# A change to a kernel

A Trainium2 kernel in raw Bass. Each change is traced through the code before it is run; then its result is given, and at the end why.

## The inputs

From the reference program:

~~~python
D_MODEL = 1024
BATCH = 1
SEQ = 512
DEPTH = 1
N_META = 16
D_MIX = 2 * D_MODEL
D_SSD = D_MIX // 2
SSD_HEAD_DIM = 64
SSD_HEADS = D_SSD // SSD_HEAD_DIM
SSD_GROUPS = 2
SSD_HEADS_PER_GROUP = SSD_HEADS // SSD_GROUPS
SSD_STATE = 128
SSD_CONV = 4
SSD_CHUNK = 256
D_XBC = D_SSD + 2 * SSD_GROUPS * SSD_STATE
D_S5 = D_MIX - D_SSD
S5_GROUP_WIDTH = 16
S5_GROUPS = D_S5 // S5_GROUP_WIDTH
S5_STATE = 64
D_FF = 4 * D_MODEL
D_IN_PROJ = D_SSD + D_XBC + SSD_HEADS + D_S5
NORM_EPS = 1e-5
DT_MIN = 0.001
DT_MAX = 0.1
_first_inputs = first_inputs
_narrow_inputs = first_inputs
DEPTH_2 = 2
CTX_LEN = 256
GRID_W = 64
CONV_DIM = 512
CONV_K = 31
NA_HEADS = 8
HEAD_DIM = 64
NA_DIM = NA_HEADS * HEAD_DIM
NA_KH_MAX = 8
NA_KW = 16
ROPE_THETA = 10000.0
FFN_DIM = 2816
FFN_CONV_K = 3
N_BRANCH = 2
EPS = 1e-6
GLU_END = 2 * CONV_DIM
QKV_END = GLU_END + 3 * NA_DIM
IN_DIM = QKV_END + N_BRANCH * D_MODEL
_drawn_inputs = setup_inputs
def setup_inputs(seed=0):
    out = dict(first_inputs(seed))
    for name, value in second_inputs(seed + 1).items():
        if name != "x":
            out[name + "_2"] = value
    return out
def setup_inputs(seed=0):
    import zlib
    import numpy as np
    out = dict(_drawn_inputs(seed))
    spreads = {}
    factors = {'lam_re': 6.675,
     'ctx_2': 2.748,
     'norm1_g_2': 8.0,
     'conv_dw_b_2': 8.0,
     'conv_ln_g_2': 8.0,
     'conv_ln_b_2': 8.0,
     'na_rpb_2': 8.0,
     'norm2_g_2': 6.392,
     'ffn_dw_b_2': 6.896,
     'final_norm_g_2': 2.837}
    for name, (base, spread) in spreads.items():
        noise = np.random.default_rng([zlib.crc32(name.encode()), seed]).standard_normal(out[name].shape)
        drawn = base * np.exp(spread * noise) if base else spread * noise
        out[name] = jnp.asarray(drawn.astype(out[name].dtype))
    for name, factor in factors.items():
        out[name] = (out[name] * factor).astype(out[name].dtype)
    return out
~~~

## The kernel

This version passes the check below. Parts that the changes do not touch are left out, as marked.

~~~python
import math
import numpy as np
import concourse.bass as bass
import concourse.mybir as mybir
from concourse.alu_op_type import AluOpType as ALU
F32 = mybir.dt.float32
F32R = mybir.dt.float32r
ACT = mybir.ActivationFunctionType
AX = mybir.AxisListType
P = 128
DM = 1024
NT = DM // P
# ... lines 13 to 21 left out
LB = 8
NB = TM // LB
# ... lines 24 to 31 left out
CHUNKS2 = [(0, 8), (8, 8), (16, 6)]
GW, GH = 64, 8
NEG = -1e30
ROUND = 12582912.0
TWO_PI_HI, TWO_PI_LO = 6.28125, 2 * math.pi - 6.28125
R = 4
CREDIT = 4
# ... lines 39 to 44 stand in the diff
MIX = {2: (4, 0), 3: (5, 1)}
VEC = {}
def vec_layout():
    at = 0
    for name, n in ([("g_mix", 8), ("cw0", 12), ("cw1", 12), ("cw2", 12), ("cw3", 12), ("cb", 12),
                     ("dtb", 1), ("alog", 1), ("dskip", 8), ("g_ssd", 8), ("b_glu", 16), ("g_s5", 8),
                     ("g_mlp", 8), ("g_final", 8), ("gf2", 8), ("c", 16), ("eps5", 1), ("eps6", 1), ("halfpi", 1), ("one", 1)]
# ... lines 52 to 60 left out
class Steps:
    def __init__(self, sem, names, first=0):
        self.sem, self.names, self.n = sem, names, len(names)
        self.first, self.taken = first, 0
    def part(self, passes):
# ... lines 66 to 68 left out
    def credit(self, eng):
        eng.nop().then_inc(self.sem, CREDIT * self.n)
    def past(self, step, i=0, back=0):
        return (i + (self.first + CREDIT - back)) * self.n + self.names.index(step) + 1
def build(nc, A, out):
    base, K = 16640, 1024
    def at(name, shape, offset, dt=F32):
        assert base + offset + int(np.prod(shape[1:])) * 4 <= 229368, name
        return nc.alloc_sbuf_tensor_at(name, shape, dt, offset=base + offset, align_bytes=4)
    def sem(name):
        return nc.alloc_semaphore(name)
    def steps(name, *names):
        s = Steps(sem(name), names)
        every_steps.append(s)
        return s
    every_steps = []
    wraw = at("wraw", [P, R, 8, P], 0)
    whi = at("whi", [P, R, 8, P], 16 * K, F32R)
    wlo = at("wlo", [P, R, 8, P], 32 * K, F32R)
    O_H, O_HC, O_X = 48 * K, 64 * K, 72 * K
    res = at("res", [P, NT, SEQ], O_H)
    resc = at("resc", [P, NT, CTX], O_HC)
# ... lines 91 to 94 left out
    O_HL = O_HH + 16 * K
    hhi = at("hhi", [P, NT, SEQ], O_HH, F32R)
    hlo = at("hlo", [P, NT, SEQ], O_HL, F32R)
    O_C = O_HL + 16 * K
# ... lines 99 to 101 left out
    O_M = O_V + NVEC * 4
    mod = at("mod", [P, 2, 48, 2], O_M)
    cs = at("cs", [P, 8, 2], O_M + 768)
    gm = at("gm", [P, 2, 2, 8, 2], O_M + 832)
    O_KC = O_M + 832 + 256
    kctx = at("kctx", [P, 4, CTX], O_KC)
    vctx = at("vctx", [P, 2, CONV], O_KC + 4 * K)
    SC = O_KC + 8 * K
    ps = nc.alloc_psum_tensor("ps", [P, 8, 512], F32)
# ... lines 111 to 118 left out
    def col(name, k=0):
        return vec[:, bass.ds(VEC[name][0] + k, 1)]
    def colr(name, n, k=0):
        return vec[:, VEC[name][0] + k:VEC[name][0] + k + n]
    landed = [sem(f"w_landed{s}") for s in range(R)]
    hi_done = [sem(f"w_hi{s}") for s in range(R)]
    lo_done = [sem(f"w_lo{s}") for s in range(R)]
    unit_done = [sem(f"unit_done{s}") for s in range(R)]
    acc_free = [sem(f"acc_free{s}") for s in range(R)]
    s_in = sem("inputs_landed")
    s_cst = sem("const_landed")
# ... lines 130 to 135 stand in the diff
        else:
            with eng.Fori(0, n) as i:
                body(i)
    def acc(s, T):
        return ps[:, 2 * s, 0:T] if T <= 512 else ps[:, 2 * s:2 * s + 2, 0:HALF]
    def flat(ap, T):
        return ap if T <= 512 else ap.rearrange("p (a b) -> p a b", a=2)
    def split_hi(act, g, i=0, rb=0):
# ... lines 144 to 150 stand in the diff
        if g >= N_UNITS:
            return
        s, rnd = slot(g, i, rb)
        pool.wait_ge(hi_done[s], rnd + 1)
        pool.tensor_tensor(wlo[:, s], wraw[:, s], whi[:, s].bitcast(F32), ALU.subtract).then_inc(lo_done[s], 1)
    def pool_units(pool, U, n, per=4):
        def body(i):
            for j in range(per):
                split_lo(pool, U + j + R, i, per // R)
        loop(pool, n, body)
    def act_units(act, U, n, per=4):
        def body(i):
            for j in range(per):
                split_hi(act, U + j + R, i, per // R)
# ... lines 165 to 171 stand in the diff
        for kt in range(nk):
            if ready is not None:
                ready(kt)
            first, end = kt == 0, kt == nk - 1
            if dual:
                parts = [(s + R * (kt // 4), 0, T)]
                first, end = kt % 4 == 0, kt % 4 == 3
# ... lines 179 to 183 left out
        last.then_inc(unit_done[s], 1)
    def read_out(g, i=0, rb=0, back=0):
        return slot(g, i, rb)[1] + 2 - back
    def all_freed(eng, U):
        for s in range(R):
            eng.wait_ge(acc_free[s], (U - 1 - s) // R + 2 if U > s else 1)
    NS = SC + 32 * K
# ... lines 191 to 194 left out
    n_sq, n_acc, n_sum, n_root, n_t, n_hi, n_lo, n_fin = (
        steps("norm_square", "sq"), steps("norm_squares_added", "acc"), steps("norm_sum", "sum"),
        steps("norm_root", "root"), steps("norm_scaled", "t"), steps("norm_hi", "hi"),
        steps("norm_lo", "lo"), steps("norm_in_place", "fin"))
    def norm_act(act, n, src, T, eps, ready=None, split=True, shift=None, dst=None):
        for kt in range(NT):
# ... lines 201 to 224 left out
        for kt in range(NT):
# ... lines 226 to 246 left out
        for kt in range(NT):
# ... lines 248 to 268 left out
    uT = at("uT", [P, NT, TM], SC)
    xbc = at("xbc", [P, XBC_TILES, NCH * CHUNK], SC + 4 * NT * TM)
# ... lines 271 to 277 left out
    s_conv = steps("conv", "conv")
    s_cz = sem("conv_pads_zero")
    s_dta, s_dtd = steps("dt_scalar", "exp", "ln"), steps("dt_vector", "absneg", "dt")
    s_xbc = steps("xbc_ready", "x")
    def proj_pe(pe):
# ... lines 283 to 285 left out
        for kt in range(NT):
# ... lines 287 to 290 left out
        loop_u(U_Z, 2, SEQ, N_META)
    def proj_act(act):
        def u_body(i):
            for j in range(4):
                s, rnd = slot(U_U + j, i, 1)
                act.wait_ge(unit_done[s], rnd + 2)
# ... lines 297 to 299 left out
        s, rnd = slot(U_DT)
        act.wait_ge(unit_done[s], rnd + 2)
# ... lines 302 to 309 left out
        def x_body(i):
            for j in range(4):
                m = i * 4 + j
                s, rnd = slot(U_XBC + j, i, 1)
                act.wait_ge(unit_done[s], rnd + 2)
# ... lines 315 to 320 left out
        def z_body(i):
            for j in range(4):
                s, rnd = slot(U_Z + j, i, 1)
                act.wait_ge(unit_done[s], rnd + 2)
                act.activation(zs[:, i * 4 + j], acc(s, SEQ), ACT.Silu).then_inc(acc_free[s], 1)
                split_hi(act, U_Z + j + R, i, 1)
        loop(act, 2, z_body)
    def proj_dve(dve):
# ... lines 329 to 343 left out
        def body(i):
            for j in range(4):
                m = i * 4 + j
                dve.wait_ge(acc_free[(U_XBC + j) % R], read_out(U_XBC + j, i, 1))
                dve.wait_ge(s_xbc.sem, s_xbc.past("x", m, 2))
                o = cac[:, j % 2]
                dve.tensor_scalar(o, cin[:, j % 2, 0:TM], col("cw0", m), col("cb", m), ALU.mult, ALU.add)
                for k in range(1, 4):
                    dve.drain()
                    ins = dve.scalar_tensor_tensor(o, cin[:, j % 2, k:k + TM], col(f"cw{k}", m), o, ALU.mult, ALU.add)
# ... lines 354 to 380 stand in the diff
                g = colr(f"n{k + 1}{l}", 8).unsqueeze(2).to_broadcast([P, 8, 2])
                dve.tensor_scalar(gm[:, l, k], mod[:, l, off:off + 8], 1.0, None, ALU.add)
                dve.drain()
                ins = dve.tensor_tensor(gm[:, l, k], gm[:, l, k], g, ALU.mult)
        ins.then_inc(s_ad, 1)
    Y = at("Y", [P, NT, NCH * CHUNK], O_HC)
    XS = O_X + 12288
    xc = at("xc", [P, XBC_TILES, CHUNK], XS)
    xdt = at("xdt", [P, 16, HEAD], XS + 6144)
    xe = at("xe", [P, 16, HEAD], XS + 10240)
    btok = at("btok", [P, 2, STATE], XS + 14336)
    cbm = at("cbm", [P, 2, CHUNK], XS + 15360)
    st = at("st", [P, 16, HEAD], XS + 16384)
    wd = at("wd", [P, 16, CHUNK], O_H)
    ce = at("ce", [P, 16, CHUNK], O_H + 8 * K)
    eb = at("eb", [P, 16, CHUNK], O_HH)
    d_v = steps("ssd_vector", "xc", "bt", "xdt", "dl", "xe", "wm", "yo", "state")
    d_p = steps("ssd_tensor", "xt", "bt", "bc", "y", "st")
    d_a = steps("ssd_scalar", "e", "w", "dte")
# ... lines 400 to 405 stand in the diff
            for m in range(8):
                last = pe.transpose(ps[:, m // 4, (m % 4) * P:(m % 4 + 1) * P], xc[:, m], ident)
            last.then_inc(d_p.sem, 1)
            for g in range(2):
                pe.transpose(ps[:, 2, g * P:(g + 1) * P], xc[:, 8 + g], ident)
            for k in range(2):
                pe.transpose(ps[:, 2, 256 + 16 * k:272 + 16 * k], ads[:, k], ident[0:16, 0:16])
            for g in range(2):
                last = pe.matmul(ps[:, 3, g * P:(g + 1) * P], xc[:, 8 + g], xc[:, 10 + g], start=True, stop=True)
            last.then_inc(d_p.sem, 1)
            for h in range(16):
                last = pe.matmul(bc[:, h], ident[0:16, h:h + 1].to_broadcast([16, P]), ads[:, 0], start=True, stop=True)
            last.then_inc(d_p.sem, 1)
            pe.wait_ge(d_v.sem, d_v.past("wm", c))
            pe.wait_ge(d_g.sem, d_g.past("ce", c))
            for h in range(16):
                o = ps[64 * (h % 2):64 * (h % 2) + 64, h // 8, (h // 2 % 4) * P:(h // 2 % 4 + 1) * P]
                pe.matmul(o, xdt[:, h], wd[:, h], start=True, stop=False)
                last = pe.matmul(o, st[:, h], ce[:, h], start=False, stop=True)
            last.then_inc(d_p.sem, 1)
            for g in range(2):
                last = pe.matmul(ps[:, 2 + g], btok[:, g], xe[:, 8 * g:8 * g + 8].rearrange("p a b -> p (a b)"),
                                 start=True, stop=True)
            last.then_inc(d_p.sem, 1)
        loop(pe, NCH, body)
    def ssd_act(act):
        def body(c):
            act.wait_ge(d_p.sem, d_p.past("bc", c))
            act.wait_ge(d_v.sem, d_v.past("state", c, 1))
            act.activation(eb[:, :], bc, ACT.Exp).then_inc(d_a.sem, 1)
            act.wait_ge(d_v.sem, d_v.past("dl", c))
            act.activation(wd[:, :], wd[:, :], ACT.Exp).then_inc(d_a.sem, 1)
            act.activation(dte[:, :], dte[:, :], ACT.Exp).then_inc(d_a.sem, 1)
        loop(act, NCH, body)
    def ssd_pool(pool):
        def body(c):
            pool.wait_ge(d_a.sem, d_a.past("e", c))
            pool.wait_ge(d_v.sem, d_v.past("xc", c))
            pool.wait_ge(d_p.sem, d_p.past("y", c, 1))
            for g in range(2):
                h = slice(8 * g, 8 * g + 8)
                ins = pool.tensor_tensor(ce[:, h], eb[:, h], xc[:, 10 + g].unsqueeze(1).to_broadcast([P, 8, CHUNK]), ALU.mult)
# ... lines 448 to 453 stand in the diff
            t = bass.ds(c * CHUNK, CHUNK)
            dve.wait_ge(d_p.sem, d_p.past("y", c, 1))
            dve.wait_ge(d_g.sem, d_g.past("ce", c, 1))
            dve.tensor_copy(ads[:, :], ad[:, :, t])
            dve.tensor_copy(xc[:, :], xbc[:, :, t]).then_inc(d_v.sem, 1)
            dve.drain()
            dve.wait_ge(d_p.sem, d_p.past("bt", c))
# ... lines 461 to 491 left out
        all_freed(dve, U_OUT1)
        dve.tensor_tensor(Y[:, :, CHUNK:], Y[:, :, CHUNK:], zs[:, :], ALU.mult).then_inc(s_yg.sem, 1)
        dve.drain()
    s_yg = steps("ssd_gated", "gated")
# ... lines 496 to 501 left out
    def add_dve(dve, U, n, dst, T, gate=None):
        def body(i):
            for j in range(4):
                s, rnd = slot(U + j, i, 1)
                dve.wait_ge(unit_done[s], rnd + 2)
                m = i * 4 + j
                d = dst[:, m, 0:T]
                if gate is None:
                    ins = dve.tensor_tensor(d, d, ps[:, s, 0:T], ALU.add)
                else:
                    ins = dve.scalar_tensor_tensor(d, ps[:, s, 0:T], gate(m), d, ALU.mult, ALU.add)
                ins.then_inc(acc_free[s], 1)
        loop(dve, n, body)
        dve.drain()
    Z1, Z2, ZB = O_HC, SC + 4 * NT * TM, O_KC
# ... lines 517 to 519 left out
    bat = at("bat", [P, 2, 4, P], Z1 + 30208)
# ... lines 521 to 525 left out
    u2 = at("u2", [P, 8, LB, 16], Z2 + 2112)
    u3 = at("u3", [P, 8, NB], Z2 + 6208)
# ... lines 528 to 533 left out
    ka = at("ka", [16, 8, LB, 16], Z2 + 20320)
    bc5 = at("bc5", [P, 4, NPAIR, 16], Z2 + 24416)
    d5 = at("d5", [16, S5_G], Z2 + 32608)
    dd = at("dd", [16, 8, 16], Z2 + 32864)
    yg = at("yg", [P, SEQ], Z2 + 11488)
    y2 = at("y2", [P, LB, 8, 16], Z2 + 2112)
    assert Z2 + 33376 + base <= 229368
# ... lines 541 to 547 stand in the diff
    LR, LI, LS, X1, X8, TH, NN, RR, CN, SN, MG, M8, DEN, AM, CR, CI, Q1, Q2 = range(18)
    E8 = 18
    def q(k):
        return pm[:, k]
    def tt(dve, o, a, b, op):
        dve.tensor_tensor(o, a, b, op)
        dve.drain()
# ... lines 555 to 571 left out
    def s5_param_dve(dve):
        dve.wait_ge(s_5in, 48)
        s, rnd = slot(U_OUT1 + 7)
        dve.wait_ge(unit_done[s], rnd + 2)
# ... lines 576 to 640 left out
    def s5_dve(dve):
        def body(i):
            pr = bass.ds(i * 4, 4)
            dve.drain()
            dve.wait_ge(f_p.sem, f_p.past("yt", i, 1))
# ... lines 646 to 665 left out
            ins.then_inc(f_v.sem, 1)
            dve.drain()
            dve.wait_ge(f_p.sem, f_p.past("u2", i))
            dve.tensor_copy(u2[0:NB].rearrange("p g k h -> p k g h"),
                                    ps[0:NB, 4:6].rearrange("p a (k g h) -> p (a k) g h", k=4, g=8)).then_inc(f_v.sem, 1)
            dve.wait_ge(f_p.sem, f_p.past("k", i))
            dve.wait_ge(f_d, (i + 1) * 128)
            dve.tensor_tensor(dd[:, :], ident[0:16, 0:16].unsqueeze(1).to_broadcast([16, 8, 16]),
                              d5[:, bass.ds(i * 8, 8)].unsqueeze(2).to_broadcast([16, 8, 16]), ALU.mult)
            dve.tensor_copy(ka[:, :], ps[0:16, 2:4].rearrange("p a (g k h) -> p (a g) k h", g=4, k=8))
            dve.drain()
            dve.tensor_tensor(ka[:, :, 0], ka[:, :, 0], dd[:, :], ALU.add).then_inc(f_v.sem, 1)
# ... lines 678 to 680 left out
            dve.wait_ge(f_p.sem, f_p.past("w", i))
# ... lines 682 to 687 left out
            dve.tensor_tensor(td, wr, ei, ALU.mult).then_inc(f_v.sem, 1)
# ... lines 689 to 700 left out
            dve.drain()
            n = NB - 1
            dve.tensor_tensor(spv[:, 0, :, 1:], ta[:, :, 0:n], tb[:, :, 0:n], ALU.subtract)
            dve.tensor_tensor(spv[:, 1, :, 1:], tc[:, :, 0:n], td[:, :, 0:n], ALU.add).then_inc(f_v.sem, 1)
            dve.drain()
            dve.wait_ge(f_p.sem, f_p.past("y", i))
            dve.tensor_copy(y2[0:NB].rearrange("p k g h -> p g k h"),
# ... lines 708 to 713 stand in the diff
        pe.wait_ge(s_m0, 1)
        all_freed(pe, U_GLU)
        def body(i):
            pe.wait_ge(f_a.sem, f_a.past("us", i))
            pe.wait_ge(f_v.sem, f_v.past("rot", i, 1))
            for k in range(LB):
                kk = LB - 1 - k
                last = pe.transpose(ps[0:NB, 4 + kk // 4, (kk % 4) * P:(kk % 4 + 1) * P], us[:, k::LB], ident)
            last.then_inc(f_p.sem, 1)
            pe.wait_ge(f_v.sem, f_v.past("ba", i))
# ... lines 724 to 727 left out
            last.then_inc(f_p.sem, 1)
            pe.wait_ge(f_v.sem, f_v.past("ka", i, 1))
# ... lines 730 to 734 left out
            last.then_inc(f_p.sem, 1)
            pe.wait_ge(f_v.sem, f_v.past("u2s", i))
            pe.wait_ge(f_v.sem, f_v.past("y2s", i, 1))
            for g in range(8):
                last = pe.transpose(ps[:, 6 + g // 4, (g % 4) * NB:(g % 4 + 1) * NB],
                                    u2[0:NB, g].rearrange("p k h -> p (k h)"), ident[0:NB, 0:NB])
            last.then_inc(f_p.sem, 1)
            pe.wait_ge(f_a.sem, f_a.past("u3", i))
            for p in range(4):
                for r in range(2):
                    for g in range(2):
# ... lines 746 to 751 stand in the diff
                o = ps[0:NB, 6 + p // 2, (p % 2) * 256:(p % 2 + 1) * 256]
                for r in range(2):
                    pe.matmul(o, spv[:, r, p], cab[:, r, p, :, 1:9].rearrange("p g k h -> p g (k h)"), start=r == 0, stop=False)
# ... lines 755 to 765 stand in the diff
        def body(i):
            act.wait_ge(f_p.sem, f_p.past("u2", i, 1))
            act.activation(us[:, :], uT[:, i], ACT.Copy).then_inc(f_a.sem, 1)
            act.wait_ge(f_p.sem, f_p.past("bat", i))
            act.activation(bat[:, :], ps[:, 0:2].rearrange("p r (q m) -> p r q m", q=4), ACT.Copy).then_inc(f_a.sem, 1)
            act.wait_ge(f_p.sem, f_p.past("u3", i))
            act.wait_ge(f_p.sem, f_p.past("y", i, 1))
            act.activation(u3[:, :].rearrange("p (a g) c -> p a (g c)", a=2),
                                   ps[:, 6:8, 0:4 * NB], ACT.Copy).then_inc(f_a.sem, 1)
            act.wait_ge(f_v.sem, f_v.past("ka", i))
            act.wait_ge(f_p.sem, f_p.past("y", i, 1))
            for k in range(LB):
                r0 = 16 * (LB - 1 - k)
                act.dma_start(mt[r0:r0 + 16, :, 16 * k:], ka[:, :, 0:LB - k].rearrange("p g k h -> p g (k h)")).then_inc(f_d, 16)
            act.wait_ge(f_p.sem, f_p.past("yt", i))
            act.wait_ge(f_v.sem, f_v.past("lo", i, 1))
            for b in range(2):
                ins = act.activation(yg[:, :].rearrange("p (c k) -> p k c", k=LB)[:, 4 * b:4 * b + 4],
                                     ps[:, b, 0:4 * NB].rearrange("p (k c) -> p k c", k=4)[:, :, NB0:], ACT.Gelu)
            ins.then_inc(f_a.sem, 1)
            act.drain()
            act.activation(hhi[:, i], yg[:, :], ACT.Copy).then_inc(f_a.sem, 1)
        loop(act, NT, body)
    def s5_ready(pe):
        return lambda kt: pe.wait_ge(f_v.sem, f_v.past("lo", kt))
    sgl = at("sgl", [P, 2, SEQ], SC + 16 * K)
    s5o = at("s5o", [P, NT, SEQ], SC)
    def pairs_pe(pe, U, n, xh, xl, T):
        loop(pe, n, lambda i: [pe_unit(pe, U + j, i, 1, xh, xl, T) for j in range(4)])
    def glu_act(act):
        act.wait_ge(f_v.sem, f_v.past("lo", NT - 1))
        def body(i):
            for j in range(2):
                split_hi(act, U_GLU + 2 * j + R, i, 1)
                s, rnd = slot(U_GLU + 2 * j + 1, i, 1)
                act.wait_ge(unit_done[s], rnd + 2)
                act.wait_ge(acc_free[(U_GLU + 2 * j) % R], read_out(U_GLU + 2 * j, i, 1, 1))
                act.activation(sgl[:, j], ps[:, s, :], ACT.Sigmoid, bias=col("b_glu", i * 2 + j + 8)).then_inc(acc_free[s], 1)
                split_hi(act, U_GLU + 2 * j + 1 + R, i, 1)
        loop(act, 4, body)
    def glu_dve(dve):
        def body(i):
            for j in range(2):
                s, rnd = slot(U_GLU + 2 * j, i, 1)
                dve.wait_ge(unit_done[s], rnd + 2)
                dve.wait_ge(acc_free[(U_GLU + 2 * j + 1) % R], read_out(U_GLU + 2 * j + 1, i, 1))
                ins = dve.scalar_tensor_tensor(s5o[:, i * 2 + j], ps[:, s, :], col("b_glu", i * 2 + j), sgl[:, j], ALU.add, ALU.mult)
                ins.then_inc(acc_free[s], 1)
            dve.drain()
        loop(dve, 4, body)
    rl = at("rl", [P, 2, SEQ], SC)
    m_v, m_h, m_l = steps("mlp_square", "v"), steps("mlp_hi", "hi"), steps("mlp_lo", "lo")
    rv = at("rv", [P, 2, SEQ], SC + 4 * K)
# ... lines 819 to 827 left out
        for kt in range(NT):
            normed("mlp")(pe)(kt)
        loop(pe, 4, chunk)
    def mlp_act(act):
        act.wait_ge(n_hi.sem, n_hi.past("hi", hi_before[NORM["mlp"]] + NT - 1))
        def chunk(c):
            for m in range(8):
                s, rnd = slot(U_FF + m, c, 4)
                act.wait_ge(unit_done[s], rnd + 2)
# ... lines 837 to 845 left out
    def mlp_dve(dve):
        def chunk(c):
# ... lines 848 to 855 left out
            for m in range(8):
                s, rnd = slot(U_FF + 8 + m, c, 4)
                dve.wait_ge(unit_done[s], rnd + 2)
# ... lines 859 to 862 left out
    qT = at("qT", [P, 4, SEQ], SC)
    kT = at("kT", [P, 4, 6 * P], SC + 8 * K)
    vT = at("vT", [P, 6, CONV], SC + 20 * K)
    pex = at("pex", [P, 2, SEQ], O_HH)
    pT = at("pT", [P, 2, SEQ], O_HH + 4 * K)
    osb = at("osb", [P, 4, CONV], SC + 40 * K + 768)
    sm = at("sm", [P, 3, 2], SC + 48 * K + 768)
    biasb = at("biasb", [P, 2, 4, 2 * P], O_HH + 8 * K)
    qst = at("qst", [P, SEQ], O_HL + 8 * K)
    kst = at("kst", [P, 6 * P], O_HL + 10 * K)
    kcs = at("kcs", [P, CTX], O_HL + 13 * K)
    raw = at("raw", [P, 2, SEQ], O_HL + 8 * K)
    rt = at("rt", [P, 2, SEQ], O_HL + 12 * K)
    vraw = at("vraw", [P, 2, SEQ], O_HH + 8 * K)
    ub = at("ub", [P, 4, SEQ + 2 * PADT], SC + 32 * K)
    co = at("co", [P, 4, SEQ], O_HH)
    cn = at("cn", [P, 4, SEQ], SC + 32 * K)
    gs = at("gs", [P, 2, SEQ], O_HH + 8 * K)
    mhi = at("mhi", [P, NT, SEQ], SC, F32R)
    mlo = at("mlo", [P, NT, SEQ], SC + 16 * K, F32R)
    gt = at("gt", [P, 2 * NT, SEQ], SC)
    mv = at("mv", [P, 2, SEQ], SC + 40 * K)
    fa = at("fa", [P, 2, 2, SEQ], SC)
    fs = at("fs", [P, 2, 2, SEQ], SC + 8 * K)
    lsq = at("lsq", [P, 4, SEQ], SC + 40 * K)
    lmu = at("lmu", [P, SEQ], O_HL)
    lrs = at("lrs", [P, SEQ], O_HL + 2 * K)
    s_bias = sem("attn_bias_landed")
    shared = {}
    U_KV = N_B1 + 2 * N_LAYER
    class Pass:
        def __init__(self, key, layer, lat, U):
# ... lines 895 to 900 left out
            def s(name, *names, passes):
                if name not in shared:
                    shared[name] = steps(name, *names)
                return shared[name].part(passes if full or name[:3] in ("qk_", "v_r", "v_t", "v_d") else 0)
# ... lines 905 to 917 left out
            self.f_a, self.f_v, self.f_h = (s("ffn_a", "a", "g", passes=22), s("ffn_v", "h", "lo", passes=22),
# ... lines 919 to 921 left out
        def gain(self, k):
            return lambda kt: gm[:, self.l, k, kt, self.ci:self.ci + 1]
        def modv(self, part):
            return lambda kt: mod[:, self.l, bass.ds(part * 8 + kt, 1), self.ci]
# ... lines 926 to 933 left out
        for kt in range(NT):
# ... lines 935 to 961 left out
    def inproj_act(act, p, glu=True):
        T = p.T
        if glu:
            def gb(i):
                for j in range(2):
                    m = i * 2 + j
                    split_hi(act, p.U + 2 * j + R, i, 1)
                    s, rnd = slot(p.U + 2 * j + 1, i, 1)
                    act.wait_ge(unit_done[s], rnd + 2)
# ... lines 971 to 974 left out
            def qb(i):
                for j in range(4):
                    s, rnd = slot(p.U + 8 + j, i, 1)
                    act.wait_ge(unit_done[s], rnd + 2)
# ... lines 979 to 985 left out
        else:
            for j in range(4):
                s, rnd = slot(p.U + j)
                act.wait_ge(unit_done[s], rnd + 2)
# ... lines 990 to 995 left out
        for j in range(4):
            s, rnd = slot(Uv + j)
            act.wait_ge(unit_done[s], rnd + 2)
# ... lines 999 to 1004 left out
    def inproj_dve(dve, p, glu=True):
        T = p.T
        if glu:
            dve.memset(ub[:, :, 0:PADT], 0.0)
            dve.memset(ub[:, :, PADT + T:2 * PADT + T], 0.0)
            def gb(i):
                for j in range(2):
                    m = i * 2 + j
                    s, rnd = slot(p.U + 2 * j, i, 1)
                    dve.wait_ge(unit_done[s], rnd + 2)
# ... lines 1015 to 1018 left out
        if p.lat:
            for part, dst in ((0, qT), (1, kT)):
                def qb(j2, part=part, dst=dst):
                    for jj in range(2):
                        j = j2 * 2 + jj
                        m = part * 4 + j
# ... lines 1025 to 1028 left out
                        if part == 0:
# ... lines 1030 to 1063 left out
    def conv_dve(dve, p):
# ... lines 1065 to 1068 left out
        def tap(k):
            for m in range(4):
                o = co[:, m, 0:T]
                dve.scalar_tensor_tensor(o, ub[:, m, bass.ds(k + 1, T)], col(f"dw{l}", k * 4 + 4 + m), o, ALU.mult, ALU.add)
# ... lines 1073 to 1081 left out
        ins = dve.tensor_tensor(cn_(p), co[:, :, 0:T], ps[:, 7, 0:T].unsqueeze(1).to_broadcast([P, 4, T]), ALU.subtract)
# ... lines 1083 to 1120 left out
    def attn_pe(pe, p):
        nj, W, nb = attn(p)
        n = 2 * nj
        all_freed(pe, p.U + 20)
        def body(hp):
# ... lines 1126 to 1144 left out
            def values(u):
# ... lines 1146 to 1148 left out
                for b in range(nb):
                    c = bass.ds(hp * P + 64 * h, 64)
# ... lines 1151 to 1172 left out
    def attn_act(act, p):
# ... lines 1174 to 1176 left out
        def body(hp):
            if p.lat:
                act.wait_ge(p.a_max.sem, p.a_max.past("max", hp * n, 1))
                act.dma_start(biasb[:, :], A["attn_bias"][p.l, hp]).then_inc(s_bias, 16)
            def exps(u):
                act.wait_ge(p.a_max.sem, p.a_max.past("max", hp * n + u))
                act.wait_ge(p.a_out.sem, p.a_out.past("out", hp * n + u, 2))
                act.activation(pex[:, u % 2, 0:W], ps[:, 4 + u % 2, 0:W], ACT.Exp, bias=sm[:, 0, u % 2:u % 2 + 1],
                               accum_out=sm[:, 1, u % 2:u % 2 + 1]).then_inc(p.a_exp.sem, 1)
            exps(0)
            for u in range(n):
                if u + 1 < n:
                    exps(u + 1)
                act.wait_ge(p.a_turn.sem, p.a_turn.past("turned", hp * n + u))
                act.wait_ge(p.a_pv.sem, p.a_pv.past("values", hp * n + u, 2))
                act.activation(pT[:, u % 2, 0:W], ps[:, 6 + u % 2, 0:W], ACT.Copy).then_inc(p.a_pt.sem, 1)
# ... lines 1193 to 1198 left out
    def attn_dve(dve, p):
        nj, W, nb = attn(p)
        n = 2 * nj
        def body(hp):
# ... lines 1203 to 1218 left out
            def outp(u):
# ... lines 1220 to 1224 left out
                dve.tensor_scalar(osb[:, j, bass.ds(hp * P + 64 * h, 64)], ps[:, u % 2, 0:64],
# ... lines 1226 to 1244 left out
    def gates_act(act, p):
        def body(i):
            for j in range(4):
                s, rnd = slot(p.U + 20 + j, i, 1)
                act.wait_ge(unit_done[s], rnd + 2)
                act.activation(gt[:, i * 4 + j, 0:p.T], ps[:, s, 0:p.T], ACT.Sigmoid).then_inc(acc_free[s], 1)
                split_hi(act, p.U + 20 + j + R, i, 1)
# ... lines 1252 to 1256 left out
        def body(i):
            for j in range(4):
                m = i * 4 + j
                split_hi(act, p.U + 36 + j + R, i, 1)
                act.wait_ge(p.m_v.sem, p.m_v.past("v", m))
                act.activation(mhi[:, m, 0:p.T], mv[:, j % 2, 0:p.T], ACT.Copy).then_inc(p.m_h.sem, 1)
        loop(act, 2, body)
    def merge_dve(dve, p):
        T = p.T
        all_freed(dve, p.U + 36)
        def body(i):
            for j in range(4):
                m = i * 4 + j
                s, rnd = slot(p.U + 36 + j, i, 1)
                dve.wait_ge(unit_done[s], rnd + 2)
                gc, ga = gt[:, m, 0:T], gt[:, m + NT, 0:T]
                dve.tensor_tensor(gc, ps[:, s, 0:T], gc, ALU.mult)
                dve.tensor_tensor(ga, ps[:, s + R, 0:T], ga, ALU.mult).then_inc(acc_free[s], 1)
                dve.drain()
                v = mv[:, j % 2, 0:T]
                dve.tensor_tensor(v, gc, ga, ALU.add).then_inc(p.m_v.sem, 1)
                dve.wait_ge(p.m_h.sem, p.m_h.past("hi", m))
                dve.tensor_tensor(mlo[:, m, 0:T], v, mhi[:, m, 0:T].bitcast(F32), ALU.subtract).then_inc(p.m_v.sem, 1)
        loop(dve, 2, body)
    def ffn_units(p):
        U = p.U + 52
# ... lines 1283 to 1285 left out
    def ffn_pe(pe, p):
        n1 = p.norm(1)
        for kt in range(NT):
            pe.wait_ge(n_lo.sem, n_lo.past("lo", hi_before[n1] + kt))
        for U, D, t0, n in ffn_units(p):
            loop(pe, n // 2, lambda i: [pe_unit(pe, U + j, i, 1, xhi, xlo, p.T) for j in range(4)])
            for kt in range(n):
                pe.wait_ge(p.f_v.sem, p.f_v.past("lo", t0 + kt))
            loop(pe, 2, lambda i: [pe_unit(pe, D + j, i, 1, hhi, hlo, p.T, n) for j in range(4)])
    def ffn_act(act, p):
        T, l = p.T, p.l
        for U, D, t0, n in ffn_units(p):
            def body(i):
                for j in range(2):
                    t = i * 2 + (t0 + j)
                    for k, name in enumerate("ag"):
                        s, rnd = slot(U + 2 * j + k, i, 1)
                        act.wait_ge(unit_done[s], rnd + 2)
                        act.wait_ge(p.f_v.sem, p.f_v.past("h", t, 2))
                        act.activation(fa[:, j, k, 0:T], ps[:, s, 0:T], ACT.Identity,
                                                 scale=col(f"fw1{l}", t + 22 * k), bias=col(f"fb{l}", t + 22 * k)).then_inc(p.f_a.sem, 1)
                        split_hi(act, U + 2 * j + k + R, i, 1)
                    act.wait_ge(acc_free[(U + 2 * j + 1) % R], read_out(U + 2 * j + 1, i, 1))
                    act.activation(fs[:, j, 0, 0:T], fa[:, j, 1, 0:T], ACT.Silu).then_inc(p.f_h.sem, 1)
                    act.wait_ge(p.f_v.sem, p.f_v.past("h", t))
                    act.activation(hhi[:, i * 2 + j, 0:T], fs[:, j, 1, 0:T], ACT.Copy).then_inc(p.f_h.sem, 1)
            loop(act, n // 2, body)
            act_units(act, D, 2)
    def ffn_dve(dve, p, last=False):
        T, l = p.T, p.l
        for U, D, t0, n in ffn_units(p):
            def body(i):
                for j in range(2):
                    t = i * 2 + (t0 + j)
                    for k, name in enumerate("ag"):
                        s = slot(U + 2 * j + k)[0]
                        dve.wait_ge(p.f_a.sem, p.f_a.past(name, t))
                        o = fa[:, j, k]
                        dve.scalar_tensor_tensor(o[:, 1:T], ps[:, s, 0:T - 1], col(f"fw0{l}", t + 22 * k), o[:, 1:T], ALU.mult, ALU.add)
                        dve.drain()
                        ins = dve.scalar_tensor_tensor(o[:, 0:T - 1], ps[:, s, 1:T], col(f"fw2{l}", t + 22 * k), o[:, 0:T - 1], ALU.mult, ALU.add)
                        ins.then_inc(acc_free[s], 1)
                    dve.wait_ge(p.f_h.sem, p.f_h.past("silu", t))
                    dve.tensor_tensor(fs[:, j, 1, 0:T], fs[:, j, 0, 0:T], fa[:, j, 0, 0:T], ALU.mult).then_inc(p.f_v.sem, 1)
                    dve.wait_ge(p.f_h.sem, p.f_h.past("hi", t))
                    h = i * 2 + j
                    dve.tensor_tensor(hlo[:, h, 0:T], fs[:, j, 1, 0:T], hhi[:, h, 0:T].bitcast(F32), ALU.subtract).then_inc(p.f_v.sem, 1)
            loop(dve, n // 2, body)
            add_dve(dve, D, 2, p.res, T, gate=p.modv(5))
    passes = [Pass("c0", 0, False, N_B1), Pass("l0", 0, True, N_B1 + N_LAYER),
              Pass("c1", 1, False, U_KV), Pass("l1", 1, True, U_KV + 8)]
    assert N_UNITS == U_KV + 8 + N_LAYER
    added = {"c0b": N_B1 + 44, "c1a": N_B1 + N_LAYER - 8, "l0b": N_B1 + N_LAYER + 44,
# ... lines 1339 to 1361 left out
    with nc.Block() as setup:
        @setup.gpsimd
        def _(pool):
            for s in every_steps:
                s.credit(pool)
            for s in range(R):
                pool.nop().then_inc(unit_done[s], 1)
                pool.nop().then_inc(acc_free[s], 1)
            pool.nop().then_inc(f_d, 128)
    with nc.Block() as block:
        @block.sync
        def _(sp):
            sp.dma_start(xin[:, :], A["x0T"]).then_inc(s_in, 16)
# ... lines 1375 to 1383 stand in the diff
                for j in range(n - n % R, n):
# ... lines 1385 to 1399 stand in the diff
            segment(U_KV + 8, N_B1 + N_LAYER, N_LAYER)
            sp.wait_ge(n_fin.sem, n_fin.past("fin", 2 * NT - 1))
            sp.dma_start(out, res[:, :]).then_inc(s_out, 16)
            sp.wait_ge(s_out, 16)
        @block.tensor
        def _(pe):
# ... lines 1406 to 1412 stand in the diff
            add_pe(pe, U_OUT1, 2, hhi, hlo, SEQ, ready=normed("ssd")(pe))
            s5_pe(pe)
            for kt in range(NT):
                pe.wait_ge(f_v.sem, f_v.past("lo", kt))
            pairs_pe(pe, U_GLU, 4, hhi, hlo, SEQ)
            norm_pe(pe, NORM["s5"], SEQ)
            add_pe(pe, U_OUT2, 2, xhi, xlo, SEQ, ready=normed("s5")(pe))
            norm_pe(pe, NORM["mlp"], SEQ)
            mlp_pe(pe)
            norm_pe(pe, NORM["final1"], SEQ)
            for p in passes:
                full = p.key != "c1"
                norm_all("pe", p, 0)(pe)
# ... lines 1426 to 1436 left out
        def _(act):
            act.wait_ge(s_cst, 32)
            act.activation(cs[:, :], colr("c", 16).rearrange("p (k c) -> p k c", c=2), ACT.Silu).then_inc(s_cs, 1)
# ... lines 1440 to 1447 left out
            act.dma_start(res[:, :], A["x0T"][:, :, N_META:]).then_inc(s_x, 16)
            norm_act(act, NORM["ssd"], ysrc, SEQ, "eps5", ready=lambda e, kt: e.wait_ge(s_yg.sem, s_yg.past("gated")), dst=(hhi, hlo))
            act.wait_ge(n_lo.sem, n_lo.past("lo", 2 * NT - 1))
            act.dma_start(pm[:, 0:3], A["s5_lam"]).then_inc(s_5in, 16)
            act.dma_start(bc5[:, :], A["s5_bc"]).then_inc(s_5in, 16)
            act.dma_start(d5[:, :], A["s5_d"]).then_inc(s_5in, 16)
            act_units(act, U_OUT1, 2)
# ... lines 1455 to 1457 left out
            norm_act(act, NORM["s5"], lambda kt: s5o[:, kt], SEQ, "eps5", ready=lambda e, kt: e.wait_ge(acc_free[(U_GLU + 2 * kt) % R], read_out(U_GLU + 2 * kt)))
# ... lines 1459 to 1461 left out
            norm_act(act, NORM["final1"], rsrc, SEQ, "eps5", ready=lambda e, kt: e.wait_ge(acc_free[(N_B1 - 8 + kt) % R], read_out(N_B1 - 8 + kt)), split=False)
            act.dma_start(resc[:, :], A["ctxT"]).then_inc(s_c, 16)
# ... lines 1464 to 1473 left out
                    norm_all("act", p, 1)(act)
                    ffn_act(act, p)
            norm_act(act, NORM["final2"], rsrc, SEQ, "eps6", ready=lambda e, kt: e.wait_ge(acc_free[(N_UNITS - 8 + kt) % R], read_out(N_UNITS - 8 + kt)), split=False)
        @block.vector
        def _(dve):
            dve.wait_ge(s_cst, 32)
# ... lines 1480 to 1492 stand in the diff
            norm_dve(dve, NORM["mlp"], rsrc, SEQ, g1("g_mlp"))
            mlp_dve(dve)
            norm_dve(dve, NORM["final1"], rsrc, SEQ, g1("g_final"), split=False)
            dve.drain()
            for p in passes:
                full = p.key != "c1"
# ... lines 1499 to 1507 left out
            norm_dve(dve, NORM["final2"], rsrc, SEQ, g1("gf2"), split=False)
        @block.gpsimd
        def _(pool):
            for g in range(R):
                split_lo(pool, g)
            pool_units(pool, U_U, 2)
# ... lines 1514 to 1520 stand in the diff
    c[:, CONST["ident"]:][:, :P] = np.eye(P)
    c[:, CONST["ones"]:][:, :P] = 1 / DM
    c[:, CONST["ones512"]:][:, :P] = 1 / CONV
    c[:, CONST["tri"]:][:, :P] = i[:, None] <= i[None, :]
    r = np.zeros((P, P))
    for m in range(P):
# ... lines 1527 to 1543 left out
def unit_stream(a):
# ... lines 1545 to 1553 left out
    for part in (w[:, o_dt + 16:], dt, w[:, DM:o_dt], w[:, :DM]):
        for u in tiles(part):
# ... lines 1556 to 1570 left out
    assert len(units) == N_B1
# ... lines 1572 to 1643 left out
def arrays_of(a):
# ... lines 1645 to 1651 left out
    out = {
        "x0T": fm(h0), "ctxT": fm(a["ctx_2"][0]), "vecs": packed_vectors(a), "consts": consts(),
        "stream": unit_stream(a), "w_ada": np.concatenate([tiles(a["w_ada_2"][l]) for l in range(2)]),
# ... lines 1655 to 1657 left out
def kernel(**inputs):
# ... lines 1659 to 1662 left out
    A = {k: nc.dram_tensor(k, v.shape, F32, kind="ExternalInput").ap() for k, v in arrays.items()}
    out = nc.dram_tensor("outT", (P, NT, SEQ), F32, kind="ExternalOutput").ap()
    build(nc, A, out)
# ... lines 1666 to 1668 left out
~~~

## The check

Each version is built for the chip and then run in the instruction-level simulator with its race detector on. The run must end, and the outputs must be finite and agree with the reference within bounds. A version can fail by a data race, a semaphore race, a deadlock, NaN or inf, wrong values, a read of memory that it has not written, or a refusal by the build. The simulator fills memory that was never written with NaN and refuses most reads of bytes that still belong to an earlier tile.

## Change 1, to the kernel above

~~~diff
--- before.py
+++ after.py
@@ -39,6 +39,8 @@
 U_U, U_DT, U_XBC, U_Z = 0, 8, 9, 21
 U_OUT1, U_GLU, U_OUT2, U_FF = 29, 37, 53, 61
 N_B1 = U_FF + 4 * 16
+N_ADA = 2 * 48
+U_ADA = U_GLU + R
 N_LAYER = 20 + 24 + 8 + 16 + 8 + 16 + 8 + 12 + 8
 N_UNITS = N_B1 + 3 * N_LAYER + 8
 WIN_AT = [0, 1, 3, 4]
@@ -130,6 +132,8 @@
     s_out = sem("out_landed")
     def slot(g, i=0, rb=0):
         return g % R, g // R + i * rb
+    def raw_round(g, i=0, rb=0):
+        return slot(g, i, rb)[1] + (N_ADA // R if g >= U_ADA else 0)
     def loop(eng, n, body):
         if n == 1:
             body(0)
@@ -144,7 +148,7 @@
         if g >= N_UNITS:
             return
         s, rnd = slot(g, i, rb)
-        act.wait_ge(landed[s], (rnd + 1) * 16)
+        act.wait_ge(landed[s], (raw_round(g, i, rb) + 1) * 16)
         act.wait_ge(unit_done[s], rnd + 1)
         act.activation(whi[:, s], wraw[:, s], ACT.Copy).then_inc(hi_done[s], 1)
     def split_lo(pool, g, i=0, rb=0):
@@ -165,7 +169,7 @@
         loop(act, min(n, (N_UNITS - R - U) // per), body)
     def pe_unit(pe, g, i, rb, xh, xl, T, nk=8, ready=None, dual=False, wide=False, c0=0):
         s, rnd = slot(g, i, rb)
-        pe.wait_ge(lo_done[s], rnd + 1)
+        pe.wait_ge(lo_done[s], raw_round(g if g < U_GLU else g + R, i, rb) + (1 if g < U_GLU else 0))
         pe.wait_ge(acc_free[s], rnd + 1)
         parts = [(s, 0, T)] if not wide else [(2 * s, 0, T)] if T <= 512 else [(2 * s, 0, HALF), (2 * s + 1, HALF, TM)]
         last = None
@@ -354,27 +358,19 @@
                 ins.then_inc(s_conv.sem, 1)
                 dve.drain()
         loop(dve, 3, body)
-    AW = SC + 16 * K
-    s_al = [sem(f"ada_landed{s}") for s in range(4)]
-    s_ap, s_ad, s_cs = steps("ada_products", "m"), sem("ada_done"), sem("silu_c")
-    araw = at("araw", [P, 4, 8, P], O_HC)
-    def ada_pe(pe):
-        pe.wait_ge(s_cs, 1)
-        all_freed(pe, U_OUT1)
-        def body(i):
-            for s in range(4):
-                pe.wait_ge(s_al[s], (i + 1) * 16)
-                o = ps[:, 7, bass.ds((i * 4 + s) * 2, 2)]
-                for kt in range(8):
-                    last = pe.matmul(o, araw[:, s, kt], cs[:, kt], start=kt == 0, stop=kt == 7)
-                last.then_inc(s_ap.sem, 1)
-        loop(pe, 24, body)
+    s_ad, s_cs = sem("ada_done"), sem("silu_c")
+    def ada_pe(pe, i, part):
+        for j in range(R):
+            g = U_ADA + 4 * part + j
+            s, rnd = slot(g, i, 3)
+            pe.wait_ge(landed[s], (rnd + 1) * 16)
+            for kt in range(8):
+                last = pe.matmul(ps[:, 3, 8 * part + 2 * j:8 * part + 2 * j + 2], wraw[:, s, kt], cs[:, kt], start=kt == 0, stop=kt == 7)
+            last.then_inc(lo_done[s], 1)
     def ada_dve(dve):
-        dve.wait_ge(s_ap.sem, s_ap.past("m", 95))
-        v = ps[:, 7, 0:192].rearrange("p (l m c) -> p l m c", l=2, c=2)
         for l in range(2):
             b = colr(f"bada{l}", 48).unsqueeze(2).to_broadcast([P, 48, 2])
-            dve.tensor_tensor(mod[:, l], v[:, l], b, ALU.add)
+            dve.tensor_tensor(mod[:, l], mod[:, l], b, ALU.add)
         dve.drain()
         for l in range(2):
             for k, off in ((0, 8), (1, 32)):
@@ -400,6 +396,7 @@
     d_g = steps("ssd_gpsimd", "ce")
     bc = ps[:, 4:8].rearrange("p a (h l) -> p (a h) l", h=4)
     def ssd_pe(pe):
+        all_freed(pe, U_OUT1)
         def body(c):
             pe.wait_ge(d_v.sem, d_v.past("xc", c))
             pe.wait_ge(d_v.sem, d_v.past("state", c, 1))
@@ -448,6 +445,8 @@
             ins.then_inc(d_g.sem, 1)
         loop(pool, NCH, body)
     def ssd_dve(dve):
+        s, rnd = slot(U_Z + 7)
+        dve.wait_ge(unit_done[s], rnd + 2)
         dve.memset(st[:, :], 0.0)
         dve.wait_ge(s_xbc.sem, s_xbc.past("x", XBC_TILES - 1))
         def body(c):
@@ -541,7 +540,7 @@
     s_5in = sem("s5_inputs")
     e_pa, e_pv = steps("s5_param_scalar", "step", "mag", "sin"), steps("s5_param_vector", "ls", "angle", "done")
     f_v = steps("s5_vector", "ba", "u2s", "ka", "rot", "sp", "y2s", "lo")
-    f_p = steps("s5_tensor", "u2", "bat", "k", "u3", "w", "y", "yt")
+    f_p = steps("s5_tensor", "u2", "bat", "k", "u3", "w", "y", "yt", "ada")
     f_a = steps("s5_scalar", "us", "bat", "u3", "g", "hi")
     f_d = sem("s5_kernel_moved")
     s_m0 = sem("s5_zeroed")
@@ -708,6 +707,8 @@
                                     ps[0:NB, 6:8].rearrange("p a (g k h) -> p (a g) k h", g=4, k=8)).then_inc(f_v.sem, 1)
             dve.wait_ge(f_a.sem, f_a.past("hi", i))
             dve.tensor_tensor(hlo[:, i], yg[:, :], hhi[:, i].bitcast(F32), ALU.subtract).then_inc(f_v.sem, 1)
+            dve.wait_ge(f_p.sem, f_p.past("ada", i))
+            dve.tensor_copy(mod[:, :].rearrange("p l m c -> p (l m c)")[:, bass.ds(i * 24, 24)], ps[:, 3, 0:24])
             dve.drain()
         loop(dve, NT, body)
     def s5_pe(pe):
@@ -746,6 +747,7 @@
                         last = pe.matmul(ps[64 * g:64 * g + 64, 4 + r, p * NB:(p + 1) * NB],
                                          bat[:, r, p, 64 * g:64 * g + 64], u3[:, 2 * p + g], start=True, stop=True)
             last.then_inc(f_p.sem, 1)
+            ada_pe(pe, i, 0)
             pe.wait_ge(f_v.sem, f_v.past("sp", i))
             pe.wait_ge(f_d, (i + 2) * 128)
             for p in range(4):
@@ -755,11 +757,14 @@
                 for g in range(2):
                     last = pe.matmul(o[:, g * P:(g + 1) * P], u3[:, 2 * p + g], mt[:, 2 * p + g], start=False, stop=g == 1)
             last.then_inc(f_p.sem, 1)
+            ada_pe(pe, i, 1)
             pe.wait_ge(f_v.sem, f_v.past("y2s", i))
             for k in range(LB):
                 last = pe.transpose(ps[:, k // 4, (k % 4) * NB:(k % 4 + 1) * NB],
                                     y2[0:NB, k].rearrange("p g h -> p (g h)"), ident[0:NB, 0:NB])
             last.then_inc(f_p.sem, 1)
+            ada_pe(pe, i, 2)
+            pe.nop().then_inc(f_p.sem, 1)
         loop(pe, NT, body)
     def s5_act(act):
         act.wait_ge(s_m0, 1)
@@ -1375,9 +1380,9 @@
             sp.dma_start(vec[:, :], A["vecs"]).then_inc(s_cst, 16)
             sp.dma_start(cst[:, :], A["consts"]).then_inc(s_cst, 16)
             def load(g, row, i=0, rb=0):
-                s, rnd = slot(g, i, rb)
+                s = g % R
                 if g >= R:
-                    sp.wait_ge(lo_done[s], rnd)
+                    sp.wait_ge(lo_done[s], raw_round(g, i, rb))
                 sp.dma_start(wraw[:, s], A["stream"][row]).then_inc(landed[s], 16)
             def segment(g, row, n):
                 loop(sp, n // R, lambda i: [load(g + j, i * R + (row + j), i, 1) for j in range(R)])
@@ -1385,15 +1390,14 @@
                     load(g + j, row + j)
             for g in range(R):
                 load(g, g)
-            segment(R, R, U_OUT1)
-            s, rnd = slot(U_Z + 7)
-            sp.wait_ge(unit_done[s], rnd + 2)
+            segment(R, R, U_ADA - R)
             def ada(i):
-                for s in range(4):
-                    sp.wait_ge(s_ap.sem, s_ap.past("m", i * 4 + s, 4))
-                    sp.dma_start(araw[:, s], A["w_ada"][i * 4 + s]).then_inc(s_al[s], 16)
-            loop(sp, 24, ada)
-            segment(U_OUT1 + R, U_OUT1 + R, N_B1 - U_OUT1 - R)
+                for j in range(R):
+                    s, rnd = slot(U_ADA + j, i, 1)
+                    sp.wait_ge(lo_done[s], rnd)
+                    sp.dma_start(wraw[:, s], A["w_ada"][i * R + j]).then_inc(landed[s], 16)
+            loop(sp, N_ADA // R, ada)
+            segment(U_ADA, U_ADA, N_B1 - U_ADA)
             segment(N_B1, N_B1, N_LAYER)
             segment(N_B1 + N_LAYER, N_B1, N_LAYER)
             segment(U_KV, N_B1 + N_LAYER + 12, 8)
@@ -1406,7 +1410,6 @@
             pe.wait_ge(s_cst, 32)
             norm_pe(pe, NORM["mix"], TM)
             proj_pe(pe)
-            ada_pe(pe)
             ssd_pe(pe)
             norm_pe(pe, NORM["ssd"], SEQ)
             pe.wait_ge(d_v.sem, d_v.past("state", NCH - 1))
@@ -1480,13 +1483,13 @@
             dve.wait_ge(s_in, 16)
             norm_dve(dve, NORM["mix"], lambda kt: xin[:, kt], TM, g1("g_mix"))
             proj_dve(dve)
-            ada_dve(dve)
             ssd_dve(dve)
             norm_dve(dve, NORM["ssd"], ysrc, SEQ, g1("g_ssd"), dst=(hhi, hlo))
             dve.wait_ge(s_x, 16)
             add_dve(dve, U_OUT1, 2, res, SEQ)
             s5_param_dve(dve)
             s5_dve(dve)
+            ada_dve(dve)
             glu_dve(dve)
             norm_dve(dve, NORM["s5"], lambda kt: s5o[:, kt], SEQ, g1("g_s5"))
             add_dve(dve, U_OUT2, 2, res, SEQ)
@@ -1514,7 +1517,8 @@
             split_lo(pool, U_DT + R)
             pool_units(pool, U_XBC, 5)
             ssd_pool(pool)
-            pool_units(pool, U_OUT1, (N_UNITS - R - U_OUT1) // R)
+            pool_units(pool, U_OUT1, 2)
+            pool_units(pool, U_GLU, (N_UNITS - R - U_GLU) // R)
 def consts():
     c = np.zeros((P, NCONST), np.float32)
     i = np.arange(P)
~~~

### Trace

1. The diff, in order.
- Constants: N_ADA = 96, U_ADA = 41.
- `raw_round` adds 24 ring rounds for g >= 41. `split_hi` uses it on `landed`, `pe_unit` on `lo_done`.
- `araw`, `s_al`, `s_ap` and the wait on `s_cs` go. `ada_pe(pe, i, part)` now reads `wraw[:, s]` and `cs`, writes `ps[:, 3, 8*part+2j : +2]` and increments `lo_done[s]`.
- `ada_dve` adds the bias to `mod` in place.
- `ssd_pe` gains `all_freed(pe, U_OUT1)`; `ssd_dve` gains a wait on unit 28.
- `f_p` gains a step "ada". `s5_dve` copies bank 3 to `mod`. `s5_pe` calls `ada_pe` after w, y and yt, then increments from a nop.
- The sync queue loads ada rows into `wraw`; the call sites of ada move; the pool unit loop is split in two.

2. Ring arithmetic. Does every ada load get its own slot count? U_ADA + j = 41, 42, 43, 44 gives slots 1, 2, 3, 0 and rounds 10, 10, 10, 11. Slot 1 has held units 1, 5, ..., 37, which is 10 units, so the first ada load waits for `lo_done[1]` >= 10. Slot 0 has held 0, ..., 40, 11 units, and waits for 11. Trip i waits for rnd + i. `ada_pe` uses `slot(g, i, 3)`: part 0 at i = 0 is round 10, wait 176 on `landed[1]`; at i = 3, part 1, round 20, wait 336; at i = 7, part 2, round 33, wait 544. The 34th load of slot 1 is the last ada load. The counts agree.

3. After ada. Unit 41 loads when `lo_done[1]` >= 10 + 24 = 34, which is 10 units plus 24 ada rows. `split_hi(41)` waits for 35 * 16, the 35th load. `pe_unit` for g = 37 waits for `raw_round(41)` = 34; unit 37 was split before any ada row could land, so 34 implies it. For g = 40, slot 0, the wait is 11 + 24 = 35 = 11 units + 24. Unit 36, in slot 0, waits for 10. The counts agree.

4. Two engines now increment `lo_done`. Can they interleave? The sync queue loads the first ada row of slot 1 only after the pool's tenth increment, and PE increments only after that load. Pool splits unit 41 only after `hi_done`, which needs the load that needs 34. The chain orders every increment. `whi`/`wlo` of 37 to 40 stay until `unit_done` lets `split_hi(41)` go: it needs 11 = 1 + 10 units. Closed.

5. Pool loop bounds. N_LAYER = 120, N_UNITS = 125 + 360 + 8 = 493. Old count (493 - 4 - 29)/4 = 115; new 2 + (493 - 4 - 37)/4 = 2 + 113 = 115. The first loop splits 33 to 40 with base g below 41, the second starts at 41 with the offset. The test on the base g is right for both.

6. Removed waits. `cs` is read by PE with no `s_cs` wait. The activation that writes it is the first on the scalar queue, and PE waits for `f_a` "us" before any ada matmul; the Trainium skill's tensor notes call that queue strict FIFO. `ssd_pe` gets `all_freed` back: slot 0 needs 28//4 + 2 = 9 = 1 + 8. `ssd_dve` waits for `unit_done[0]` >= 9, i.e. units 0, ..., 28, so projection matmuls are over. The `mod` copy writes columns i * 24 to i * 24 + 23, 8 trips fill 192 = 2 * 48 * 2, and `ada_dve` follows the drain. No gap here.

7. Bank 3 in the S5 loop. Who else uses it? The step "k" goes to banks 2 and 3, and DVE reads it with `dve.tensor_copy(ka[:, :], ps[0:16, 2:4].rearrange("p a (g k h) -> p (a g) k h", g=4, k=8))`. With g = 4, k = 8, h = 16 that is 512 columns of each bank, partitions 0 to 15. `ada_pe` part 0 writes columns 0 to 7 of bank 3 on all partitions. Is the copy finished when PE starts part 0 of the same trip?
PE's waits from the "k" increment to part 0 are: `f_v` "u2s" i, `f_v` "y2s" i-1, `f_a` "u3" i, then `landed[s]`. In `f_v` the order is ba, u2s, ka, so "u2s" i precedes the copy; DVE increments it before it waits for "k". "y2s" i-1 belongs to the trip before. Act's u3 activation waits for `f_p` "u3" i and "y" i-1, and its wait for `f_v` "ka" i comes only afterwards. `landed` depends on the sync queue and `lo_done`, never on this DVE copy.

8. Could a later PE wait cover it? `pe.wait_ge(f_v.sem, f_v.past("sp", i))` and `pe.wait_ge(f_d, (i + 2) * 128)` would both imply the copy, but they stand after `ada_pe(pe, i, 0)`. They protect parts 1 and 2 only. At i = 0: PE finishes k, transposes u2, runs w, then with 176 landed on slot 1 issues a start matmul to bank 3, columns 0:2. DVE meanwhile may be at its `dd` multiply or inside the `ka` copy. All PE lines from the "k" increment to this call are printed, so no unseen wait can close it. The pair shares bytes (group 4, k = 0, h = 0 to 7) as well as bank and quadrant 0, which the Trainium skill's PSUM page calls a collision between two engines. The same holds for i = 4 and i = 7.

9. The reverse edge: k of trip i+1 overwrites bank 3 while DVE copies to `mod`? PE waits for "ba" i+1 first, which DVE increments after the copy and its drain. Closed.

10. The "ada" step comes from `pe.nop().then_inc(f_p.sem, 1)`. DVE uses `past("ada", i)` to read columns 0:24. The Trainium skill's PSUM page says a nop waits only for dispatch of earlier matmuls, so part 2 may be in flight while DVE reads; the increment could even precede that of "yt". This is a second fault, but later in each trip and dependent on how the nop is modelled.

11. Weighing. The ring counts, the bounds and the moved waits hold. The part 0 write against the `ka` copy has no order on any schedule and is met in trip 0, before the first nop. The forecast is a data race in PSUM bank 3 between TensorE's ada matmuls and the DVE read of the S5 kernel; the nop's race is behind it.

Verdict before the run: it fails with a data race (chance of passing: 5 in 100).

### Result

The version failed with a data race.

~~~text
PsumBankConflict: PSUM bank conflict (core 0): PE WRITE(ps) and the earlier DVE READ(ps) both use PSUM bank 3, partitions 0-31, and nothing orders them: the earlier instruction is DVE instruction #486 and engine PE is only synchronized with DVE instructions through #484.
Prior Instruction I-12515 : DVE TensorCopy out=[dt.float32@ka_109_set:[[1024, 16], [1, 1024]]] in=[dt.float32@ps_set+1024:[[4096, 16], [1, 1024]]] 
Current Instruction I-1466 :  PE Matmult wait:S[w_landed1]>=R[PE_tmp_1463] out=[dt.float32@ps_set+1536:[[4096, 128], [1, 2]]] in=[dt.float32@cs_61_set:[[16, 128], [1, 2]], dt.float32@wraw_49_set+1024:[[4096, 128], [1, 128]]] start_tensor_calc=True stop_tensor_calc=False tile_size=(128, 128) tile_position=(0, 0) 
~~~

## Trying a fix

Steps 7 and 8 found it: `ps_set+1536` is part 0, columns 0:2, on `w_landed1`; #486 is the `ka` copy, past #484. Part 0 needs "ka" i. Two kindred gaps: step 10's nop, and the `mod` copy after "lo", unordered against unit 39's bank 3 write.

~~~diff
--- before.py
+++ after.py
@@ -541,5 +541,5 @@
     e_pa, e_pv = steps("s5_param_scalar", "step", "mag", "sin"), steps("s5_param_vector", "ls", "angle", "done")
     f_v = steps("s5_vector", "ba", "u2s", "ka", "rot", "sp", "y2s", "lo")
-    f_p = steps("s5_tensor", "u2", "bat", "k", "u3", "w", "y", "yt", "ada")
+    f_p = steps("s5_tensor", "u2", "bat", "k", "u3", "w", "y", "yt")
     f_a = steps("s5_scalar", "us", "bat", "u3", "g", "hi")
     f_d = sem("s5_kernel_moved")
@@ -706,8 +706,8 @@
             dve.tensor_copy(y2[0:NB].rearrange("p k g h -> p g k h"),
                                     ps[0:NB, 6:8].rearrange("p a (g k h) -> p (a g) k h", g=4, k=8)).then_inc(f_v.sem, 1)
+            dve.wait_ge(f_p.sem, f_p.past("yt", i))
+            dve.tensor_copy(mod[:, :].rearrange("p l m c -> p (l m c)")[:, bass.ds(i * 24, 24)], ps[:, 3, 0:24])
             dve.wait_ge(f_a.sem, f_a.past("hi", i))
             dve.tensor_tensor(hlo[:, i], yg[:, :], hhi[:, i].bitcast(F32), ALU.subtract).then_inc(f_v.sem, 1)
-            dve.wait_ge(f_p.sem, f_p.past("ada", i))
-            dve.tensor_copy(mod[:, :].rearrange("p l m c -> p (l m c)")[:, bass.ds(i * 24, 24)], ps[:, 3, 0:24])
             dve.drain()
         loop(dve, NT, body)
@@ -748,4 +748,5 @@
                                          bat[:, r, p, 64 * g:64 * g + 64], u3[:, 2 * p + g], start=True, stop=True)
             last.then_inc(f_p.sem, 1)
+            pe.wait_ge(f_v.sem, f_v.past("ka", i))
             ada_pe(pe, i, 0)
             pe.wait_ge(f_v.sem, f_v.past("sp", i))
@@ -759,4 +760,5 @@
             last.then_inc(f_p.sem, 1)
             ada_pe(pe, i, 1)
+            ada_pe(pe, i, 2)
             pe.wait_ge(f_v.sem, f_v.past("y2s", i))
             for k in range(LB):
@@ -764,6 +766,4 @@
                                     y2[0:NB, k].rearrange("p g h -> p (g h)"), ident[0:NB, 0:NB])
             last.then_inc(f_p.sem, 1)
-            ada_pe(pe, i, 2)
-            pe.nop().then_inc(f_p.sem, 1)
         loop(pe, NT, body)
     def s5_act(act):
~~~

"ka" i follows the bank 3 read and needs only "k" and older DMA counts, so the wait cannot deadlock. All ada matmuls now precede the yt transposes, whose last one signals completion. The `mod` copy precedes "lo", which PE awaits before the GLU units reach bank 3. Dropping the "ada" step changes increments, credits and waits together. Left-out S5 lines and untested ring ordering remain the main risk. Chance of passing: 85 in 100.

The patched version passed the check.

The pass confirms that the wait on "ka" `i` removes the reported race. It proves neither the mended nop nor the moved `mod` copy alone, and the patched version was not run on a chip. The patch cures the fault and keeps the ring; it gives up part 2's place behind the yt transposes. The forecast's "needs only" is false: "ka" also stands behind `f_p.past("u2", i)`, and lines 646 to 665 are left out.

## Why change 1 failed

Two engines on one PSUM bank and quadrant need an order; the rule is in the message and on the PSUM page that step 8 cites. Before the change ada wrote bank 7 and ran ahead of the S5 loop, and PE's next write to bank 3 stood behind later waits.

By that page a chip would be harmed whenever the two accesses overlap: a collision error and wrong read data. The shared columns could also be overwritten before they are read.

The trace in hindsight. The forecast was right; steps 7 and 8 decided it, by listing PE's waits before part 0. One remark in step 5 is false, without effect on the forecast: `split_lo` never calls `raw_round`. It waits only for `hi_done[s]` at `rnd + 1`, so the pool loops carry no offset and no test on the base g. The unit counts of that step are right.

Step 9's "Closed" holds for trips 0 to 6, but the trace missed the exit of the loop. GLU unit 39 (slot 3) writes bank 3 after PE waits for no DVE step of the loop later than "lo" 7, and in the failing version that increment precedes the last copy to `mod`. The patched version puts the copy ahead of "lo".

Step 10's nop fault was not reached by the failing run. In the patched version the nop and its "ada" step are gone: part 2 precedes the yt transposes, and DVE waits for "yt", incremented by the last transpose itself.

The failing run stopped in the S5 loop, so it did not test the counts that step 3 gives for units 37 and later. The passing run agrees with them.

To carry over. When work is moved into a loop and borrows a PSUM bank there, list every access to that bank by other engines in the same 32-partition quadrants, reads and writes, in the trip and after the last one, and find what orders each against the new accesses. Where the other access comes first, the wait must stand before the first new write; a wait standing after that write protects only the later ones. Where the new access is a read, as in the copy to `mod`, the next access to the bank by another engine in the same quadrants, read or write, must be ordered after it too.
